# A change to a kernel

A Trainium2 kernel in raw Bass. Each change is traced through the code before it is run; then its result is given, and at the end why.

## The inputs

From the reference program:

~~~python
D_MODEL = 1024
BATCH = 1
SEQ = 512
DEPTH = 2
MEM_LEN = 256
EPS = 1e-6
NEG_INF = -1e30
FORCE_SCORE = 1e4
POOL_WIDTH = D_MODEL // 2
POOL_WINDOWS = (2, 4, 8, 16)
POOL_GROUPS = len(POOL_WINDOWS)
POOL_GROUP_DIM = POOL_WIDTH // POOL_GROUPS
DN_WIDTH = D_MODEL - POOL_WIDTH
DN_HEAD_DIM = 128
DN_HEADS = DN_WIDTH // DN_HEAD_DIM
DN_CONV = 4
DN_CHUNK = 64
A_SIZES = (POOL_WIDTH, DN_WIDTH, DN_WIDTH, DN_WIDTH, DN_WIDTH, DN_HEADS, DN_HEADS)
IN_A_COLS = POOL_WIDTH + 4 * DN_WIDTH + 2 * DN_HEADS
NSA_HEAD_DIM = 64
NSA_HEADS = D_MODEL // NSA_HEAD_DIM
NSA_GROUPS = 4
NSA_REP = NSA_HEADS // NSA_GROUPS
NSA_KV = NSA_GROUPS * NSA_HEAD_DIM
CMP_LEN = 32
CMP_STRIDE = 16
CMP_HIDDEN = 2 * NSA_HEAD_DIM
SLC_LEN = 64
SLC_TOP = 16
WINDOW = 512
NSA_QBLOCK = 32
C_SIZES = (D_MODEL, NSA_KV, NSA_KV, NSA_KV, NSA_KV, NSA_KV, NSA_KV, 3 * NSA_HEADS)
IN_C_COLS = D_MODEL + 6 * NSA_KV + 3 * NSA_HEADS
XA_HEADS = 4
XA_HEAD_DIM = D_MODEL // XA_HEADS
FF_DIM = 4 * D_MODEL
def setup_inputs(seed=0):
    out = dict(first_inputs(seed))
    for name, value in second_inputs(seed + 1).items():
        if name != "x":
            out[name + "_2"] = value
    return out
def setup_inputs(seed=0):
    import zlib
    import numpy as np
    out = dict(_drawn_inputs(seed))
    spreads = {}
    factors = {'c_pe_k': 8.0,
     'xa_ln': 8.0,
     'xa_mem_ln': 4.777,
     'a_q_gain_2': 8.0,
     'a_k_gain_2': 8.0,
     'a_sinks_2': 8.0,
     'b_conv_b_2': 8.0,
     'c_gamma_2': 8.0}
    for name, (base, spread) in spreads.items():
        noise = np.random.default_rng([zlib.crc32(name.encode()), seed]).standard_normal(out[name].shape)
        drawn = base * np.exp(spread * noise) if base else spread * noise
        out[name] = jnp.asarray(drawn.astype(out[name].dtype))
    for name, factor in factors.items():
        out[name] = (out[name] * factor).astype(out[name].dtype)
    return out
~~~

## The kernel

This version passes the check below. Parts that the changes do not touch are left out, as marked.

~~~python
from contextlib import ExitStack
import concourse.bass as bass
from concourse import mybir
F32 = mybir.dt.float32
U32 = mybir.dt.uint32
ALU = mybir.AluOpType
ACT = mybir.ActivationFunctionType
AX = mybir.AxisListType
P = 128
D = 1024
KB = D // P
T1 = 512
META = 16
T2 = T1 + META
# ... lines 15 to 18 left out
NT2 = (T2 + P - 1) // P
# ... lines 20 to 41 left out
LEVELS = [1, 2, 4, 8, 16, 32, 64]
# ... lines 43 to 47 left out
CONST_AT = {}
# ... lines 49 to 58 left out
PARAM_AT = {}
# ... lines 60 to 64 left out
NARROW = {"beta": (0, 4), "alpha": (4, 4), "nsa_gate": (8, 48), "ig": (56, 8), "fg": (64, 8)}
N_NARROW = 72
# ... lines 67 to 71 left out
    before = list(NORM.values())[-1]["group0"] if NORM else 0
# ... lines 73 to 84 left out
_norm("final", 8, 1)
_norm("A0", 8, 1)
_norm("A0_qk", 1, 10)
_norm("B", 8, 1)
_norm("B_h", 2, 8)
_norm("C", 8, 1)
_norm("C_o", 1, 8)
# ... lines 92 to 102 stand in the diff
def normed(name):
    return NORM[name]["group0"] + NORM[name]["groups"]
def rooted(name):
    return NORM[name]["index"] + 1
def spread_before(name):
    return sum(N["groups"] for N in NORM.values() if N["groups"] > 1 and N["index"] < NORM[name]["index"])
# ... lines 109 to 113 left out
def build(nc, x_in, mem_in, meta_in, w_tiles, w_narrow, w_cmp, consts, pick_halves, params, out, stop=None):
    ctx = ExitStack()
    with ctx:
# ... lines 117 to 123 left out
        Z = sb("Z", [P, 32 * T2])
        AUX = sb("AUX", [P, 20 * T2])
# ... lines 126 to 128 left out
        nar = sb("nar", [P, KB, N_NARROW])
# ... lines 130 to 132 left out
        def K(name, a=0, b=None):
            at, w = CONST_AT[name]
            return cst[:, at + a:at + (w if b is None else b)]
        def K2(name, width):
            at = CONST_AT[name][0]
            return cst[:, at:at + width]
        def Q(name, a=0, b=None):
            at, w = PARAM_AT[name]
            return par[:, at + a:at + (w if b is None else b)]
        def blocks(buf, T, at=0, n=None):
# ... lines 143 to 145 left out
        X1, X2 = blocks(xn, T1, 0, 8), blocks(xn, T2, 0, 8)
        A1, A2 = blocks(AUX, T1, 0, 20), blocks(AUX, T2, 0, 20)
# ... lines 148 to 156 left out
        lin_done = sem("lin_done")
# ... lines 158 to 163 left out
        norm_rows = sem("norm_rows")
        xn_whole = sem("xn_whole")
        norm_bc = sem("norm_bc")
        norm_done = sem("norm_done")
        dve_step = sem("dve_step")
        act_step = sem("act_step")
        t_ps = sem("t_ps")
        t_sb = sem("t_sb")
        mile = sem("mile")
# ... lines 173 to 193 left out
        hg_diff, hg_exp, hg_mul, hg_ps, hg_att, hg_end, hg_endexp, hg_k, hg_act = (
            sem(n) for n in ("hg_diff", "hg_exp", "hg_mul", "hg_ps", "hg_att", "hg_end", "hg_endexp", "hg_k", "hg_act"))
        hg_kt, hg_ktsb, hg_o, hg_osb, hg_ds, hg_st = (
            sem(n) for n in ("hg_kt", "hg_ktsb", "hg_o", "hg_osb", "hg_ds", "hg_st"))
        IO_LOADS = 5
        per = {"delta": 24, "mem0": 4, "nsa": 22, "mem1": 4, "win0": 9, "mlstm": 25, "hgrn": 10}
        STEPS_BY = {n: sum(list(per.values())[:i + 1]) for i, n in enumerate(per)}
        SLOPE = [2.0 ** (-8.0 * (h + 1) / 16) for h in range(16)]
        N_S, N_BANK = 4, 3
# ... lines 203 to 221 left out
        gate_rows = AUX[:, 9528:10040]
# ... lines 223 to 225 left out
        def nsa_jobs():
            jobs = []
# ... lines 228 to 255 left out
        def memory_jobs():
            jobs = []
            for h in range(4):
                for i in range(4):
                    q = slice(P * i, P * i + P)
                    jobs.append(dict(nq=P, nk=MEM, scale=1.0 / 16, group=h * 4 + i, first=True, last=True, gate=None,
                                     slope=None, tab=None, sink=None,
                                     scores=[(Z1[:, 2 * h + e, q], xk[:, 2 * h + e, :]) for e in range(2)],
# ... lines 264 to 268 left out
        def window_jobs(layer):
            jobs = []
# ... lines 271 to 292 left out
        for name, jobs in STAGES:
# ... lines 294 to 338 left out
        ML_USES = ["row", "row", "piece"]
# ... lines 340 to 343 left out
        def ml_bank(n, kind="row"):
            at = [i for i, k in enumerate(ML_USES) if k == kind][n - 1]
            return PX[:, at % 2, :]
        def last_of_half(j, c):
            return j == max(J for J, C, _a, _e in ML_PIECES if C == c)
        AC = AUX[:, 0:8 * T2].rearrange("p (h t) -> p h t", h=8)
# ... lines 350 to 352 left out
        kD = [Z[:, hz + T2 * (2 + j):hz + T2 * (3 + j)] for j in range(2)]
        EQ = [Z[:, hz + T2 * (4 + j):hz + T2 * (5 + j)] for j in range(4)]
        h0 = hz + 8 * T2
# ... lines 356 to 361 stand in the diff
            return [(0, 0, T)] if T <= 512 else [(0, 0, T // 2), (1, T // 2, T)]
        def norm_spec(name):
            L = lambda n, i, w=8: [Q(n, w * i + b, w * i + b + 1) for b in range(w)]
            r1b, r2b = [res1[:, b, :] for b in range(8)], [resid[:, b, :] for b in range(8)]
            x1b, x2b = [X1[:, b, :] for b in range(8)], [X2[:, b, :] for b in range(8)]
            if name == "a":
                return r1b, x1b, L("a_ln", 0), 1.0 / D, T1
            if name == "c":
                return r1b, x1b, L("c_ln", 0), 1.0 / D, T1
            if name[:2] in ("xa", "ff"):
                return r1b, x1b if name[:2] == "xa" else [A1[:, 8 + b, :] for b in range(8)], L(name[:2] + "_ln", int(name[2])), 1.0 / D, T1
            if name[:3] == "mem":
                return ([memx[:, b, :] for b in range(8)], [memn[:, b, :] for b in range(8)],
                        L("xa_mem_ln", int(name[3])), 1.0 / D, MEM)
            if name == "final":
                return r1b, r1b, L("final_ln", 0), 1.0 / D, T1
            if name in ("A0", "B", "C", "A1"):
                return r2b, x2b, L("norm_gain", ("A0", "B", "C", "A1").index(name)), 1.0 / D, T2
            if name == "dn_qk":
                bl = [A1[:, b, :] for b in range(8)]
                return bl, bl, [float(P) ** -0.5] * 4 + [1.0] * 4, 1.0, T1
            if name == "dn_o":
                bl = [A1[:, 4 + b, :] for b in range(4)]
                return bl, bl, [Q("o_norm")] * 4, 1.0 / P, T1
            if name in ("A0_qk", "A1_qk"):
                i = int(name[1])
                bl = [Z2[:, b, :] for b in range(10)]
                return bl, bl, [Q("q_gain", i, i + 1)] * 8 + [Q("k_gain", i, i + 1)] * 2, 1.0 / 64, T2
            if name == "B_h":
                bl = [Z2[:, 16 + b, :] for b in range(16)]
                return bl, bl, L("b_h_gain", 0, 16), 1.0 / 256, T2
            if name == "C_o":
                bl = [Z2[:, b, :] for b in range(8)]
                return bl, bl, L("c_o_gain", 0), 1.0 / P, T2
# ... lines 396 to 419 left out
        def lin_src(name):
            T = LIN[name]["T"]
# ... lines 422 to 441 left out
        last_tile = LIN[LAST_LIN[LAYERS[-1]]]["tile0"] + LIN[LAST_LIN[LAYERS[-1]]]["tiles"]
# ... lines 443 to 447 left out
        def factors(name):
            T = norm_spec(name)[-1]
            return std_buf[:, NORM[name]["index"] % 2, 0:T]
        block = ctx.enter_context(nc.Block())
        @block.sync
        def _(sp):
# ... lines 454 to 467 left out
        def _(pe):
            nt = [0]
            def t_step():
                n = nt[0]
                nt[0] += 1
                if n >= 4:
                    pe.wait_ge(t_sb, n - 3)
                return PX[:, n % 4, :]
            def norm(name, ready=()):
                src, dst, gain, inv, T = norm_spec(name)
                N = NORM[name]
                G = N["groups"]
                at = 2 * (N["index"] % 2)
# ... lines 481 to 515 left out
            def linear(name, ready):
                L = LIN[name]
                T, ks = L["T"], L["ks"]
                src = lin_src(name)
# ... lines 520 to 522 left out
                with pe.Fori(0, L["tiles"] // step) as i:
                    for t in range(step):
                        kc = t % ks
                        pe.wait_ge(ring_in[t % 2], (L["tile0"] // 2 + t // 2 + 1) * 16 + i * (8 * step))
# ... lines 527 to 535 left out
            def attention(name):
                jobs, J0, G0 = JOBS[name], job0[name], group0[name]
                pe.wait_ge(t_sb, nt[0])
                def scores(n):
                    job, J = jobs[n], J0 + n
                    if J >= N_BANK:
                        pe.wait_ge(sc_max if TABLED[J - N_BANK] else sc_exp, J - N_BANK + 1)
                    for e, (q, k) in enumerate(job["scores"]):
                        mm = pe.matmul(sc_bank[J % N_BANK][0:job["nq"], 0:job["nk"]], q, k, start=e == 0,
                                       stop=e == len(job["scores"]) - 1)
                    mm.then_inc(sc_ps, 1)
                def turn(n):
                    job, J = jobs[n], J0 + n
                    pe.wait_ge(sc_nrm, J + 1)
                    if J >= N_BANK:
                        pe.wait_ge(pt_sb, J - N_BANK + 1)
                    nq = job["nq"]
                    for c, (k0, kn, _) in enumerate(job["chunks"]):
                        mm = pe.transpose(pt_bank[J % N_BANK][0:kn, P * c:P * c + nq], Sbuf[J % N_S][0:nq, k0:k0 + kn],
                                          ident[0:nq, 0:nq])
                    mm.then_inc(pt_ps, 1)
                def values(n):
                    job, J = jobs[n], J0 + n
                    G = G0 + job["group"]
                    pe.wait_ge(pt_sb, J + 1)
                    if job["first"] and G >= 2:
                        pe.wait_ge(o_done, G - 1)
                    nq = job["nq"]
                    for e in range(len(job["chunks"][0][2])):
                        for c, (k0, kn, v) in enumerate(job["chunks"]):
                            mm = pe.matmul(PL[:, 2 * (G % 2), P * e:P * e + nq], v[e],
                                           PTbuf[J % N_BANK][0:kn, P * c:P * c + nq],
                                           start=job["first"] and c == 0,
# ... lines 569 to 581 stand in the diff
                for name in ("beta", "alpha"):
                    at, w = NARROW[name]
                    ps = t_step()
                    for k in range(KB):
                        mm = pe.matmul(ps[0:w, 0:T1], nar[:, k, at:at + w], X1[:, k, :], start=k == 0, stop=k == KB - 1)
                    mm.then_inc(t_ps, 1)
                pe.wait_ge(mile, 1)
                for g in range(4):
                    ps = t_step()
                    pe.matmul(ps, Q("pool_w", P * g, P * g + P), pool_y[:, g, :], start=True, stop=True).then_inc(t_ps, 1)
                norm("dn_qk")
                pe.wait_ge(norm_done, normed("dn_qk"))
                pe.wait_ge(mile, 2)
                for row in (rb, rg):
                    for h in range(H4):
                        ps = t_step()
                        pe.matmul(ps, K("pick", P * h, P * h + P)[0:4, :], row[0:4, 0:T1], start=True,
                                  stop=True).then_inc(t_ps, 1)
# ... lines 600 to 602 left out
                    mm.then_inc(t_ps, 1)
# ... lines 604 to 675 left out
            def memory(l, before):
# ... lines 677 to 681 left out
                pe.wait_ge(norm_std, rooted(f"xa{l}"))
                pe.wait_ge(psum_free, evacuated(f"xq{l}"))
                for j in range(2):
                    for q in range(2):
# ... lines 686 to 688 left out
                        mm.then_inc(t_ps, 1)
                attention(f"mem{l}")
                linear(f"xo{l}", [(o_done, group0[f"mem{l}"] + 16)])
            def feed_forward(l):
                norm(f"ff{l}")
                linear(f"f1{l}", [(norm_done, normed(f"ff{l}"))])
                linear(f"f2{l}", [(ff_hid, 32 * (l + 1))])
# ... lines 696 to 707 stand in the diff
                    pe.matmul(ps, K("half_swap"), Z1[:, blk, :], start=True, stop=True).then_inc(t_ps, 1)
                pe.wait_ge(t_sb, nt[0])
                pe.wait_ge(cmp_in, 16)
                for x in range(2):
# ... lines 712 to 719 left out
                    mm.then_inc(t_ps, 1)
                for blk in (14, 18):
                    for j in range(4):
                        ps = t_step()
# ... lines 724 to 729 stand in the diff
                        pe.matmul(ps, K("half_swap"), Z1[:, blk + b, :], start=True, stop=True).then_inc(t_ps, 1)
                ps = t_step()
                for i in range(4):
                    mm = pe.transpose(ps[:, 48 * i:48 * i + 48], gate_rows[0:48, P * i:P * i + P], ident[0:48, 0:48])
                mm.then_inc(t_ps, 1)
                ps = t_step()
                pe.matmul(ps[:, 0:124], Q("w2_k"), hid[:, 0, :], start=True, stop=True).then_inc(t_ps, 1)
# ... lines 737 to 739 left out
                mm.then_inc(t_ps, 1)
                attention("nsa")
                linear("c_out", [(o_done, group0["nsa"] + 32)])
            def window(i):
# ... lines 744 to 748 left out
                pe.wait_ge(norm_done, normed(n + "_qk"))
# ... lines 750 to 770 left out
            def mlstm():
# ... lines 772 to 775 left out
                for name in ("ig", "fg"):
                    at, w = NARROW[name]
# ... lines 778 to 818 left out
                def values(h, p):
                    j, c, a, e = ML_PIECES[p]
                    w = min(P, T2 - P * j)
                    if p == 0 and h:
                        pe.wait_ge(ml_sb, h)
                        pe.wait_ge(ml_den, h)
                    pe.wait_ge(ml_p, NP * h + p + 1)
                    o = c * (T2 // 2)
                    pw = Dbuf[h % 2][0:w, Doff[j] + a - P * j:Doff[j] + e - P * j]
                    fl = dict(start=j == 0, stop=last_of_half(j, c))
                    for x in range(2):
                        pe.matmul(PL[:, 2 * x + c, a - o:e - o], vt_b[0:w, j, 256 * h + P * x:256 * h + P * x + P],
                                  pw, **fl)
                    mm = pe.matmul(PX[:, 2 + c, a - o:e - o], K("ones")[0:w, :], pw, **fl)
                    if p == NP - 1:
                        mm.then_inc(ml_acc, 1)
# ... lines 835 to 854 left out
            def hgrn():
# ... lines 856 to 869 left out
                NL = len(LEVELS) + 1
# ... lines 871 to 893 left out
                def output(h, c):
                    if c == 0:
                        pe.wait_ge(hg_att, NL * (h + 1))
                        pe.wait_ge(hg_ktsb, h + 1)
                    w = min(P, T2 - P * c)
                    m = NT2 * h + c
                    if m >= 2:
                        pe.wait_ge(hg_osb, m - 1)
                    o = PL[:, 1 + 2 * (m % 2), 0:w]
                    pe.wait_ge(hg_st, (NT2 - 1) * h + c) if m else None
                    if c:
                        pe.matmul(o, SH[(c - 1) % 2], qA[h % 2][:, P * c:P * c + w], start=True, stop=False)
                    pe.matmul(o, vt_c[0:w, c, P * h:P * h + P], attH[h % 2][0:w, c, 0:w],
                              start=c == 0, stop=True).then_inc(hg_o, 1)
                    if c < NT2 - 1:
                        pe.matmul(PL[:, 2, 0:P], kTt[h % 2][:, c, :], vt_c[:, c, P * h:P * h + P],
                                  start=True, stop=True).then_inc(hg_ds, 1)
# ... lines 911 to 942 left out
        def _(act):
# ... lines 944 to 950 left out
            def t_step():
                n = nt[0]
                nt[0] += 1
                act.wait_ge(t_ps, n + 1)
                return PX[:, n % 4, :]
# ... lines 956 to 961 left out
            def norm(name, ready):
                src, dst, gain, inv, T = norm_spec(name)
                N = NORM[name]
# ... lines 965 to 970 left out
                        act.wait_ge(lin_done, 2 * LIN[host]["tile0"] + 1)
# ... lines 972 to 991 left out
            def gate(name, func):
                L = LIN[name]
                T = L["T"]
                with act.Fori(0, L["tiles"] // 2) as i:
                    for r in range(4):
                        act.wait_ge(lin_done, 2 * L["tile0"] + r + 1 + i * 4)
                        act.wait_ge(gate_done, GATE0[name] + r - 1 + i * 4)
                        act.activation(pair(gate_tmp[:, r % 2, 0:T], T), psb(PL, 2 * (r % 2), T), func).then_inc(psum_free, 1)
            def attention(name):
                jobs, J0 = JOBS[name], job0[name]
                def exps(n):
# ... lines 1003 to 1008 left out
                    if job["tab"] is not None:
                        src, scale = Sbuf[b], -1.0
                    else:
                        src, scale = sc_bank[J % N_BANK], job["scale"]
                        if J >= N_S:
                            act.wait_ge(pt_ps, J - N_S + 1)
                    act.activation(Sbuf[b][0:nq, 0:job["nk"]], src[0:nq, 0:job["nk"]], ACT.Exp, scale=scale,
                                   bias=nm[b][0:nq], accum_out=sm[b][0:nq]).then_inc(sc_exp, 1)
                def turned(n):
                    job, J = jobs[n], J0 + n
                    nq, b = job["nq"], J % N_BANK
                    act.wait_ge(pt_ps, J + 1)
                    if J >= N_BANK:
                        act.wait_ge(pv_done, J - N_BANK + 1)
                    full = [c for c, ch in enumerate(job["chunks"]) if ch[1] == P]
                    rest = [c for c, ch in enumerate(job["chunks"]) if ch[1] < P]
                    parts = ([(0, len(full), P)] if full else []) + [(c, 1, job["chunks"][c][1]) for c in rest]
                    for m, (c, w, kn) in enumerate(parts):
# ... lines 1027 to 1037 stand in the diff
            def delta(ready):
                norm("a", ready)
                for b in range(12):
                    act.wait_ge(conv_done, b + 1)
                    act.activation(A1[:, b, :], A1[:, b, :], ACT.Silu).then_inc(conv_act, 1)
                ps = t_step()
                act.activation(rb[0:4, 0:T1], ps[0:4, 0:T1], ACT.Sigmoid).then_inc(t_sb, 1)
                ps = t_step()
                step(act.activation(r1[0:4, 0:T1], ps[0:4, 0:T1], ACT.Identity, bias=Q("dt_bias")[0:4]))
                act.activation(r2[0:4, 0:T1], ps[0:4, 0:T1], ACT.Abs, bias=Q("dt_bias")[0:4]).then_inc(t_sb, 1)
                act.wait_ge(t_sb, nt[0])
# ... lines 1049 to 1051 left out
                for g in range(4):
                    ps = t_step()
                    act.activation(X1[:, g, :], ps, ACT.Identity, scale=Q("pool_scale", g, g + 1)).then_inc(t_sb, 1)
                norm("dn_qk", [(conv_act, 12)])
                for dstB, dstC in ((betaB, beC), (gcB, gcC)):
                    for h in range(H4):
                        ps = t_step()
                        act.activation(dstB[:, h, :], ps, ACT.Copy).then_inc(t_sb, 1)
                    ps = t_step()
                    act.activation(dstC, ps[:, 0:16].rearrange("p (c h) -> p c h", c=4), ACT.Copy).then_inc(t_sb, 1)
                act.wait_ge(t_sb, nt[0])
# ... lines 1063 to 1077 left out
                for c in range(4):
# ... lines 1079 to 1083 left out
                    act.activation(A1[:, 4:8, P * c:P * c + P], PX[:, 2, :].rearrange("p (h d) -> p h d", h=4),
# ... lines 1085 to 1087 left out
            def memory(l, ready):
                norm(f"mem{l}", ready + [(mem_sem, 16 * (l + 1))])
                norm(f"xa{l}", [])
                for j in range(2):
                    for q in range(2):
                        ps = t_step()
                        act.activation(xvt[:, j, 512 * q:512 * q + 512], ps, ACT.Copy).then_inc(t_sb, 1)
# ... lines 1095 to 1102 stand in the diff
                    ps = t_step()
                    act.activation(two[0:64, x, g, :], Z1[0:64, 8 + b, :], ACT.Copy)
                    act.activation(two[64:128, x, g, 0:T1 - 1], ps[64:128, 1:T1], ACT.Copy)
                    act.activation(two[0:64, x, g + 1, :], ps[0:64, :], ACT.Copy)
                    act.activation(two[64:128, x, g + 1, 0:T1 - 1], Z1[64:128, 8 + b, 1:T1], ACT.Copy).then_inc(t_sb, 1)
                for x in range(2):
                    ps = t_step()
                    step(act.activation(pecol[:, x:x + 1], ps[:, 124:125], ACT.Copy))
                    act.activation(hid[:, x, :], ps[:, 0:124], ACT.Silu, bias=pecol[:, x:x + 1]).then_inc(t_sb, 1)
                act.wait_ge(pads, 1)
                for vp in (vpad_s, vpad_w):
                    for j in range(4):
# ... lines 1115 to 1120 stand in the diff
                        act.activation(Z1[:, blk + b, :], ps, ACT.Copy).then_inc(t_sb, 1)
                ps = t_step()
                step(act.activation(gates, ps[:, 0:192].rearrange("p (i g) -> p i g", i=4), ACT.Copy))
                act.activation(gates[:, 0, 0:46:3], gates[:, 0, 0:46:3], ACT.Identity, scale=K("cmp_any", 0, 1)
                               ).then_inc(t_sb, 1)
                ps = t_step()
                act.activation(ck, ps[:, 0:124], ACT.Copy).then_inc(t_sb, 1)
                ps = t_step()
                act.activation(cvpad[0:NCMP, :, 64:128], ps[0:NCMP, 0:256].rearrange("p (g c) -> p g c", g=4),
                               ACT.Copy).then_inc(t_sb, 1)
                attention("nsa")
            def window(i, ready):
# ... lines 1133 to 1136 left out
                for j in range(NT2):
                    w = min(P, T2 - P * j)
                    ps = t_step()
                    act.activation(vpad_a[0:w, j, :, 64:128], ps[0:w, 0:256].rearrange("p (g c) -> p g c", g=4),
                                   ACT.Copy).then_inc(t_sb, 1)
                for b in range(2):
                    for c, a, e in halves(T2):
                        ps = t_step()
                        act.activation(Z2[:, 28 + b, a:e], ps[:, 0:e - a], ACT.Copy).then_inc(t_sb, 1)
                attention(f"win{i}")
                gate(n + "_z", ACT.Silu)
            def mlstm(ready):
# ... lines 1149 to 1203 left out
            def hgrn(ready):
# ... lines 1205 to 1225 left out
                NL = len(LEVELS)
                def ends(h):
                    act.wait_ge(hg_end, h + 1)
                    act.activation(qA[h % 2][:, P:T2], AC[:, h, P:T2], ACT.Exp)
                    act.activation(kD[h % 2][:, 0:T1], kD[h % 2][:, 0:T1], ACT.Exp).then_inc(hg_endexp, 1)
# ... lines 1231 to 1234 left out
                def output(h, c):
                    w = min(P, T2 - P * c)
                    m = NT2 * h + c
                    act.wait_ge(hg_o, m + 1)
                    act.activation(Z2[:, h, P * c:P * c + w], PL[:, 1 + 2 * (m % 2), 0:w], ACT.Copy).then_inc(hg_osb, 1)
# ... lines 1240 to 1285 left out
        def _(dve):
            own = [0]
            def counted(ins):
                own[0] += 1
                ins.then_inc(dve_step, 1)
# ... lines 1291 to 1295 left out
            def mark(ins):
                ins.then_inc(mile, 1)
                nmile[0] += 1
            def add_squares(name, b):
                N, T = NORM[name], norm_spec(name)[-1]
                dve.wait_ge(norm_sq, N["block0"] + b + 1)
                if b >= 2:
                    dve.wait_ge(norm_sq_used, N["block0"] + b - 1)
                dve.tensor_tensor(acc_buf[:, 0:T], acc_buf[:, 0:T], sq_buf[:, (N["block0"] + b) % 4, 0:T],
# ... lines 1305 to 1313 stand in the diff
                    add_squares(name, 7)
            def norm(name):
                src, dst, gain, inv, T = norm_spec(name)
                N = NORM[name]
                rows = P if N["groups"] == 1 else 20 if "_qk" in name and name[0] == "A" else N["groups"]
                rs = std_buf[0:rows, N["index"] % 2, 0:T]
                if name in PREPARED_IN and PREPARED_IN[name] is None:
                    dve.wait_ge(norm_done, normed("final"))
                    for b in range(8):
                        prepare(name, b)
                dve.wait_ge(norm_std, rooted(name))
# ... lines 1325 to 1331 stand in the diff
                        dve.wait_ge(norm_bc, spread_before(name) + g + 1)
                        rs = psb(PX, 2 * (g % 2), T)
                    for b in range(N["per"]):
                        i = g * N["per"] + b
                        o, x = (dst[i], src[i]) if N["groups"] == 1 else (pair(dst[i], T), pair(src[i], T))
                        ins = dve.scalar_tensor_tensor(o, x, gain[i], rs, ALU.mult, ALU.mult)
                    ins.then_inc(norm_done, 1)
            def from_psum(name, d, ps):
                kind, by = evac(name)[0], SCALED_BY.get(name)
                f = pair(factors(by), LIN[name]["T"]) if by else None
                if kind == "add":
                    ins = dve.tensor_tensor(d, d, ps, ALU.add)
                elif kind == "relu2":
                    ins = dve.scalar_tensor_tensor(d, ps, 0.0, f, ALU.max, ALU.mult)
                elif by:
                    ins = dve.tensor_tensor(d, ps, f, ALU.mult)
# ... lines 1348 to 1350 left out
            def copy_out(name, u):
                L = LIN[name]
                dve.wait_ge(lin_done, 2 * (L["tile0"] + (u // 2) * L["ks"] + L["ks"] - 1) + u % 2 + 1)
# ... lines 1354 to 1367 left out
            def linear(name, first=0):
# ... lines 1369 to 1371 left out
                L = LIN[name]
                kind, dst = evac(name)
# ... lines 1374 to 1377 left out
                    with dve.Fori(first, L["tiles"] // per) as i:
                        for r in range(nu):
                            dve.wait_ge(lin_done, 2 * (L["tile0"] + (r // 2) * ks + ks - 1) + r % 2 + 1 + i * (2 * per))
# ... lines 1381 to 1388 left out
                    with dve.Fori(0, L["tiles"] // per) as i:
# ... lines 1390 to 1393 left out
            def attention(name):
                jobs, J0, G0 = JOBS[name], job0[name], group0[name]
                def bias_max(n):
# ... lines 1397 to 1404 left out
                    src = sc_bank[J % N_BANK][0:nq, 0:nk]
# ... lines 1406 to 1424 left out
                def output(n):
                    job, J = jobs[n], J0 + n
                    if not job["last"]:
                        return
                    G = G0 + job["group"]
                    dve.wait_ge(pv_done, J + 1)
# ... lines 1431 to 1443 stand in the diff
                    ins = dve.scalar_tensor_tensor(d[:, s:T], src[:, 0:T - s], w(3 - s), d[:, s:T], ALU.mult, ALU.add)
                    if s < 3:
                        step(ins)
                ins.then_inc(conv_done, 1)
            def delta():
                norm("a")
                wa, wb = A1[:, 12:16, :], A1[:, 16:20, :]
                def window_sum(lv):
                    src, dst = [(Z1[:, 0:4, :], wa), (wa, wb), (wb, wa), (wa, wb)][lv]
                    g, sh = slice(lv, 4), 1 << lv
                    counted(dve.tensor_copy(dst[:, g, 0:sh], src[:, g, 0:sh]))
                    step(dve.tensor_tensor(dst[:, g, sh:], src[:, g, sh:], src[:, g, 0:T1 - sh], ALU.add))
# ... lines 1456 to 1530 left out
                for c in range(4):
# ... lines 1532 to 1536 left out
                    for h in range(H4):
                        ins = dve.scalar_tensor_tensor(ST[:, h, :], ST[:, h, :], egB[:, h, P * c + P - 1:P * c + P],
# ... lines 1539 to 1563 left out
            def mlstm():
# ... lines 1565 to 1592 left out
                def normalised(h, part):
# ... lines 1594 to 1597 left out
                    else:
# ... lines 1599 to 1603 left out
                        ins = dve.tensor_tensor(o, o, den, ALU.mult)
# ... lines 1605 to 1607 left out
                for h in range(8):
                    D = Dbuf[h % 2]
# ... lines 1610 to 1629 left out
                    ins = dve.scalar_tensor_tensor(pair(den, T2), psb(PX, 2, T2), -1.0, pair(den, T2), ALU.mult, ALU.max)
# ... lines 1631 to 1638 left out
            def hgrn():
# ... lines 1640 to 1656 left out
                def decay_and_key(h):
# ... lines 1658 to 1660 left out
                    dve.tensor_scalar(AC[:, h, :], AC[:, h, :], 1e-19, None, ALU.max).then_inc(hg_diff, 1)
                    step(dve.tensor_scalar(s, s, -1.0, 1.0, ALU.mult, ALU.add))
                    counted(dve.tensor_scalar(s, s, omlb[:, h:h + 1], None, ALU.mult))
                def cumulate(h):
                    dve.wait_ge(hg_exp, h + 1)
                    for c in range(NT2):
                        w = min(P, T2 - P * c)
                        cs = slice(P * c, P * c + w)
                        ins = dve.tensor_tensor_scan(AC[:, h, cs], S2[:, 0, cs], AC[:, h, cs], 0.0, ALU.mult, ALU.add)
                    return ins
                for u in range(LIN["C_in"]["units"]):
# ... lines 1672 to 1676 left out
                    if 12 <= u < 19:
                        counted(cumulate(u - 12))
                    if u == 19:
                        mark(cumulate(7))
# ... lines 1681 to 1710 stand in the diff
                    _, El, Eu = views(L, EQ[n % 4])
                    _, kl, _u = views(L, Z2[:, 8 + h, :])
                    _, _l, qu = views(L, Z2[:, h, :])
                    counted(dve.tensor_tensor(El, El, kl, ALU.mult))
                    dve.tensor_tensor(Eu, Eu, qu, ALU.mult).then_inc(hg_mul, 1)
                def fill(h, v):
                    m = (NL + 1) * h + v
                    dve.wait_ge(hg_ps, m + 1)
                    ps, att = PX[:, 2 * (m % 2), :].rearrange("p (c t) -> p c t", c=4), attH[h % 2]
                    if v == 0:
                        if h >= 2:
                            dve.wait_ge(hg_o, NT2 * (h - 1))
                        counted(dve.tensor_tensor(att[:, 0:4, :], ps, K("ident").rearrange("p (a t) -> p a t", a=1)
                                                  .broadcast_to([P, 4, P]), ALU.mult))
                        dve.tensor_tensor(att[0:META, 4, 0:META], PX[0:META, 2 * (m % 2) + 1, 0:META],
                                          K("ident")[0:META, 0:META], ALU.mult).then_inc(hg_att, 1)
# ... lines 1727 to 1731 left out
                    ins = dve.copy_predicated(att[:, 0:4, :], mk.rearrange("p (a t) -> p a t", a=1)
                                              .broadcast_to([P, 4, P]), ps)
                    if LEVELS[v - 1] < META:
                        counted(ins)
                        ins = dve.copy_predicated(att[0:META, 4, 0:META], mk[0:META, 0:META],
                                                  PX[0:META, 2 * (m % 2) + 1, 0:META])
                    ins.then_inc(hg_att, 1)
                def state(h, c):
                    dve.wait_ge(hg_ds, (NT2 - 1) * h + c + 1)
                    if c == 0:
                        dve.tensor_copy(SH[0], PL[:, 2, 0:P]).then_inc(hg_st, 1)
                    else:
# ... lines 1744 to 1760 stand in the diff
                            if n == NL + 2:
# ... lines 1762 to 1769 stand in the diff
                norm("C_o")
                linear("C_z")
                linear("C_out")
            dve.wait_ge(io_in, 16 * IO_LOADS)
            dve.sem_inc(gate_done, 2)
            for layer in LAYERS:
# ... lines 1776 to 1795 left out
                elif layer == "final":
                    norm("final")
                elif layer in ("win0", "win1"):
                    window(int(layer[3]))
                elif layer == "mlstm":
                    mlstm()
                else:
# ... lines 1803 to 1816 stand in the diff
            if "nsa" in LAYERS:
                pool.wait_ge(norm_rows, rooted("mem0"))
                pool.wait_ge(norm_done, normed("mem0"))
                pool.dma_start(w1, w_cmp).then_inc(cmp_in, 16)
                pool.wait_ge(psum_free, evacuated("f20"))
# ... lines 1822 to 1828 stand in the diff
            for i in range(2):
                if f"win{i}" in LAYERS:
                    if i == 0:
                        pool.wait_ge(norm_done, normed("final"))
                    else:
# ... lines 1834 to 1844 stand in the diff
    c = {}
    c["ident"] = np.eye(P)
# ... lines 1847 to 1873 left out
def kernel(**inputs):
# ... lines 1875 to 1878 left out
    def tiles(w):
# ... lines 1880 to 1928 left out
~~~

## The check

Each version is built for the chip and then run in the instruction-level simulator with its race detector on. The run must end, and the outputs must be finite and agree with the reference within bounds. A version can fail by a data race, a semaphore race, a deadlock, NaN or inf, wrong values, a read of memory that it has not written, or a refusal by the build. The simulator fills memory that was never written with NaN and refuses most reads of bytes that still belong to an earlier tile. The race detector takes semaphore waits and drains, with what follows from them, as order. Queue order serves between TensorE's matmuls and transposes, except in the row-tile case below; on another engine it does not order a compute instruction's write after an earlier compute instruction's read, whatever the distance. It also counts as data races, when nothing orders them, two engines on one PSUM bank and 32-partition quadrant, reads included; two matmuls from different row tiles of one tiling mode into one bank and quadrant; and two Pool instructions in which different Q7 cores both read or both write the same 16 partitions, the cores being counted from each operand's start partition. A wait on an engine's compute instruction covers its earlier compute instructions. Most reads of SBUF or PSUM bytes last written under another tensor's name are refused, padding included.

## Change 1, to the kernel above

~~~diff
--- before.py
+++ after.py
@@ -92,11 +92,11 @@
 _norm("A1", 8, 1)
 _norm("A1_qk", 1, 10)
 PREPARED_IN = {"mem0": "a_out", "xa0": "xv0", "ff0": "xo0", "c": "f20", "mem1": "c_out", "xa1": "xv1", "ff1": "xo1",
-               "A0": None, "B": "A0_out", "C": "B_out", "A1": "C_out"}
+               "final": "f21", "A0": None, "B": "A0_out", "C": "B_out", "A1": "C_out"}
 SCALED_BY = {"xk0": "mem0", "xv0": "mem0", "xq0": "xa0", "f10": "ff0", "c_in": "c", "xk1": "mem1", "xv1": "mem1",
              "xq1": "xa1", "f11": "ff1", "A0_in": "A0", "B_in": "B", "C_in": "C", "A1_in": "A1"}
 LAYER_OF = {"mem0": "mem0", "xa0": "mem0", "ff0": "ff0", "c": "nsa", "mem1": "mem1", "xa1": "mem1", "ff1": "ff1",
-            "A0": "win0", "B": "mlstm", "C": "hgrn", "A1": "win1"}
+            "final": "final", "A0": "win0", "B": "mlstm", "C": "hgrn", "A1": "win1"}
 WHOLE = {"c": "c_in", "A0": "A0_in", "B": "B_in", "C": "C_in", "A1": "A1_in"}
 def whole(name):
     return list(WHOLE).index(name) + 1
@@ -356,6 +356,10 @@
         attH = [Z[:, h0 + 640 * j:h0 + 640 * (j + 1)].rearrange("p (c t) -> p c t", c=5) for j in range(2)]
         kTt = [Z[:, h0 + 1280 + 512 * j:h0 + 1792 + 512 * j].rearrange("p (c t) -> p c t", c=4) for j in range(2)]
         SH = [Z[:, h0 + 2304 + 128 * j:h0 + 2432 + 128 * j] for j in range(2)]
+        def views(L, x):
+            n = (T2 if L < META else T1) // (2 * L)
+            v = x[:, 0:n * 2 * L].rearrange("p (n u l) -> p n u l", u=2, l=L)
+            return n, v[:, :, 0, :], v[:, :, 1, :]
         def psb(Pt, b, T):
             return Pt[:, b, 0:T] if T <= 512 else Pt[:, b:b + 2, 0:T // 2]
         def halves(T):
@@ -569,13 +573,14 @@
                                            stop=job["last"] and c == len(job["chunks"]) - 1)
                     mm.then_inc(pv_done, 1)
                 scores(0)
-                for n in range(len(jobs) + 2):
-                    if n + 1 < len(jobs):
-                        scores(n + 1)
-                    if 1 <= n <= len(jobs):
-                        turn(n - 1)
-                    if n >= 2:
-                        values(n - 2)
+                scores(1)
+                for n in range(len(jobs) + 3):
+                    if n + 2 < len(jobs):
+                        scores(n + 2)
+                    if 2 <= n < len(jobs) + 2:
+                        turn(n - 2)
+                    if n >= 3:
+                        values(n - 3)
             def delta():
                 norm("a")
                 linear("a_in", [(norm_done, normed("a"))])
@@ -696,12 +701,6 @@
             def nsa():
                 norm("c")
                 linear("c_in", [(norm_done, normed("c"))])
-                at, w = NARROW["nsa_gate"]
-                ps = t_step()
-                pe.wait_ge(xn_whole, whole("c"))
-                for k in range(KB):
-                    mm = pe.matmul(ps[0:w, 0:T1], nar[:, k, at:at + w], X1[:, k, :], start=k == 0, stop=k == KB - 1)
-                mm.then_inc(t_ps, 1)
                 pe.wait_ge(psum_free, evacuated("c_in"))
                 for blk in (8, 9, 10, 11):
                     ps = t_step()
@@ -724,6 +723,12 @@
                         for b in range(2):
                             mm = pe.transpose(ps[:, P * b:P * b + P], Z1[:, blk + b, P * j:P * j + P], ident)
                         mm.then_inc(t_ps, 1)
+                at, w = NARROW["nsa_gate"]
+                ps = t_step()
+                pe.wait_ge(xn_whole, whole("c"))
+                for k in range(KB):
+                    mm = pe.matmul(ps[0:w, 0:T1], nar[:, k, at:at + w], X1[:, k, :], start=k == 0, stop=k == KB - 1)
+                mm.then_inc(t_ps, 1)
                 for blk in (12, 16):
                     for b in range(2):
                         ps = t_step()
@@ -1027,11 +1032,11 @@
                         v = lambda x: x[0:kn, P * c:P * (c + w)].rearrange("p (c q) -> p c q", c=w)[:, :, 0:nq]
                         ins = act.activation(v(PTbuf[b]), v(pt_bank[b]), ACT.Copy)
                     ins.then_inc(pt_sb, 1)
-                for n in range(len(jobs) + 1):
+                for n in range(len(jobs) + 2):
                     if n < len(jobs):
                         exps(n)
-                    if n >= 1:
-                        turned(n - 1)
+                    if n >= 2:
+                        turned(n - 2)
             def mark(ins):
                 ins.then_inc(amile, 1)
                 am[0] += 1
@@ -1095,8 +1100,6 @@
                 attention(f"mem{l}")
             def nsa(ready):
                 norm("c", ready)
-                ps = t_step()
-                act.activation(gate_rows[0:48, :], ps[0:48, :], ACT.Sigmoid).then_inc(t_sb, 1)
                 act.wait_ge(psum_free, evacuated("c_in"))
                 for b in range(4):
                     x, g = b // 2, 2 * (b % 2)
@@ -1115,6 +1118,8 @@
                         ps = t_step()
                         act.activation(vp[:, j, :, 64:128], ps[:, 0:256].rearrange("p (g c) -> p g c", g=4),
                                        ACT.Copy).then_inc(t_sb, 1)
+                ps = t_step()
+                act.activation(gate_rows[0:48, :], ps[0:48, :], ACT.Sigmoid).then_inc(t_sb, 1)
                 for blk in (14, 18):
                     for b in range(2):
                         ps = t_step()
@@ -1305,9 +1310,10 @@
                                   ALU.add).then_inc(norm_sq_used, 1)
             def prepare(name, b):
                 src, dst, gain, inv, T = norm_spec(name)
-                ins = dve.tensor_scalar(dst[b], src[b], gain[b], None, ALU.mult)
-                if b == 7:
-                    ins.then_inc(norm_done, 1)
+                if name != "final":
+                    ins = dve.tensor_scalar(dst[b], src[b], gain[b], None, ALU.mult)
+                    if b == 7:
+                        ins.then_inc(norm_done, 1)
                 if b >= 2:
                     add_squares(name, b - 1)
                 if b == 7:
@@ -1325,7 +1331,7 @@
                 dve.reciprocal(rs, rs).then_inc(norm_rows, 1)
                 if N["groups"] == 1:
                     dve.wait_ge(norm_rows, rooted(name))
-                if name in PREPARED_IN:
+                if name in PREPARED_IN and name != "final":
                     return
                 for g in range(N["groups"]):
                     if N["groups"] > 1:
@@ -1431,13 +1437,13 @@
                     for e, o in enumerate(job["outs"]):
                         ins = dve.tensor_copy(o, PL[:, 2 * (G % 2), P * e:P * e + job["nq"]])
                     ins.then_inc(o_done, 1)
-                for n in range(len(jobs) + 3):
+                for n in range(len(jobs) + 4):
                     if n < len(jobs):
                         bias_max(n)
                     if 1 <= n <= len(jobs):
                         normalise(n - 1)
-                    if n >= 3:
-                        output(n - 3)
+                    if n >= 4:
+                        output(n - 4)
             def conv(src, d, w, T):
                 step(dve.tensor_scalar(d, src, w(3), None, ALU.mult))
                 for s in range(1, 4):
@@ -1681,30 +1687,10 @@
                 dve.wait_ge(mile, 7)
                 dve.wait_ge(t_sb, STEPS_BY["hgrn"])
                 NL = len(LEVELS)
-                def ends(h):
-                    if h >= 2:
-                        dve.wait_ge(hg_kt, h - 1)
-                        dve.wait_ge(hg_o, NT2 * (h - 1))
-                    A = AC[:, h, 0:T1].rearrange("p (c t) -> p c t", t=P)
-                    dve.tensor_tensor(kD[h % 2][:, 0:T1].rearrange("p (c t) -> p c t", t=P),
-                                      A[:, :, P - 1:P].broadcast_to([P, 4, P]), A, ALU.subtract).then_inc(hg_end, 1)
                 def decayed_ends(h):
                     dve.wait_ge(hg_endexp, h + 1)
                     counted(dve.tensor_tensor(qA[h % 2][:, P:T2], qA[h % 2][:, P:T2], Z2[:, h, P:T2], ALU.mult))
                     dve.tensor_tensor(kD[h % 2][:, 0:T1], kD[h % 2][:, 0:T1], Z2[:, 8 + h, 0:T1], ALU.mult).then_inc(hg_k, 1)
-                def views(L, x):
-                    n = (T2 if L < META else T1) // (2 * L)
-                    v = x[:, 0:n * 2 * L].rearrange("p (n u l) -> p n u l", u=2, l=L)
-                    return n, v[:, :, 0, :], v[:, :, 1, :]
-                def diff(n):
-                    h, L = n // NL, LEVELS[n % NL]
-                    if n >= 4:
-                        dve.wait_ge(hg_ps, (NL + 1) * ((n - 4) // NL) + (n - 4) % NL + 2)
-                    cnt, Al, Au = views(L, AC[:, h, :])
-                    _, El, Eu = views(L, EQ[n % 4])
-                    m = Al[:, :, L - 1:L].broadcast_to([P, cnt, L])
-                    counted(dve.tensor_tensor(El, m, Al, ALU.subtract))
-                    dve.tensor_tensor(Eu, Au, m, ALU.subtract).then_inc(hg_diff, 1)
                 def times(n):
                     h, L = n // NL, LEVELS[n % NL]
                     dve.wait_ge(hg_exp, 8 + n + 1)
@@ -1744,17 +1730,12 @@
                         dve.wait_ge(hg_st, (NT2 - 1) * h + c)
                         dve.scalar_tensor_tensor(SH[c % 2], SH[(c - 1) % 2], eA[:, h, c:c + 1], PL[:, 2, 0:P],
                                                  ALU.mult, ALU.add).then_inc(hg_st, 1)
-                ends(0)
-                diff(0)
-                diff(1)
                 for h in range(8):
                     for v in range(1, NL + 1):
                         n = NL * h + v - 1
                         if v == 1 and h:
                             fill(h - 1, NL)
                         times(n)
-                        if n + 2 < NL * 8:
-                            diff(n + 2)
                         if v == 1:
                             decayed_ends(h)
                         if h and 3 <= v < 2 + NT2:
@@ -1762,8 +1743,6 @@
                                 dve.wait_ge(amile, 7)
                             state(h - 1, v - 3)
                         fill(h, v - 1)
-                        if v == NL and h < 7:
-                            ends(h + 1)
                 fill(7, NL)
                 for c in range(NT2 - 1):
                     state(7, c)
@@ -1803,14 +1782,42 @@
                     hgrn()
         @block.gpsimd
         def _(pool):
-            def finish_norm(name):
+            def finish_norm(name, b):
                 L = LIN[WHOLE[name]]
-                dst = norm_spec(name)[1]
-                pool.wait_ge(lin_done, 2 * (L["tile0"] + L["tiles"]))
-                pool.wait_ge(norm_rows, rooted(name))
-                for d in dst:
-                    ins = pool.tensor_tensor(d, d, factors(name), ALU.mult)
-                ins.then_inc(xn_whole, 1)
+                if b == 0:
+                    pool.wait_ge(lin_done, 2 * (L["tile0"] + L["tiles"]))
+                    pool.wait_ge(norm_rows, rooted(name))
+                d = norm_spec(name)[1][b]
+                ins = pool.tensor_tensor(d, d, factors(name), ALU.mult)
+                if b == 7:
+                    ins.then_inc(xn_whole, 1)
+            def hgrn():
+                NL = len(LEVELS)
+                def ends(h):
+                    if h >= 2:
+                        pool.wait_ge(hg_kt, h - 1)
+                        pool.wait_ge(hg_o, NT2 * (h - 1))
+                    A = AC[:, h, 0:T1].rearrange("p (c t) -> p c t", t=P)
+                    pool.tensor_tensor(kD[h % 2][:, 0:T1].rearrange("p (c t) -> p c t", t=P),
+                                      A[:, :, P - 1:P].broadcast_to([P, 4, P]), A, ALU.subtract).then_inc(hg_end, 1)
+                def diff(n):
+                    h, L = n // NL, LEVELS[n % NL]
+                    if n >= 4:
+                        pool.wait_ge(hg_ps, (NL + 1) * ((n - 4) // NL) + (n - 4) % NL + 2)
+                    cnt, Al, Au = views(L, AC[:, h, :])
+                    _, El, Eu = views(L, EQ[n % 4])
+                    m = Al[:, :, L - 1:L].broadcast_to([P, cnt, L])
+                    pool.tensor_tensor(El, m, Al, ALU.subtract)
+                    pool.tensor_tensor(Eu, Au, m, ALU.subtract).then_inc(hg_diff, 1)
+                pool.wait_ge(mile, 7)
+                pool.wait_ge(t_sb, STEPS_BY["hgrn"])
+                ends(0)
+                for n in range(NL * 8):
+                    diff(n)
+                    if n % NL == 4 and n // NL < 7:
+                        ends(n // NL + 1)
+                    if n % NL == 5:
+                        finish_norm("C", n // NL)
             if "mem0" in LAYERS:
                 pool.wait_ge(mile, 4)
                 pool.dma_start(memx, mem_in).then_inc(mem_sem, 16)
@@ -1822,7 +1829,8 @@
                 nc.gpsimd.memset(vpad_s, 0.0)
                 nc.gpsimd.memset(vpad_w, 0.0)
                 nc.gpsimd.memset(cvpad, 0.0).then_inc(pads, 1)
-                finish_norm("c")
+                for b in range(8):
+                    finish_norm("c", b)
             if "mem1" in LAYERS:
                 pool.wait_ge(o_done, group0["nsa"] + 32)
                 pool.dma_start(memx, mem_in).then_inc(mem_sem, 16)
@@ -1834,11 +1842,13 @@
                         pool.wait_ge(psum_free, evacuated("C_out"))
                     pool.dma_start(pick64, pick_halves).then_inc(pick_in, 16)
                     nc.gpsimd.memset(vpad_a, 0.0).then_inc(pads, 1)
-                    finish_norm(f"A{i}")
+                    for b in range(8):
+                        finish_norm(f"A{i}", b)
                 if i == 0 and "mlstm" in LAYERS:
-                    finish_norm("B")
+                    for b in range(8):
+                        finish_norm("B", b)
                 if i == 0 and "hgrn" in LAYERS:
-                    finish_norm("C")
+                    hgrn()
 def _constants():
     import numpy as np
     p = np.arange(P)
~~~

### Trace

1. Hunks.
 - `PREPARED_IN`/`LAYER_OF` gain `"final"`, hosted by `f21`.
 - `views` moves to shared scope.
 - PE attention: scores run two jobs ahead, `turn(n - 2)`, `values(n - 3)`; touches sc_bank, pt_bank, PL, Sbuf, PTbuf.
 - PE and ACT: the nsa gate t_step moves after the eight value transposes; touches gate_rows, t_ps, t_sb, X1.
 - ACT attention: `turned(n - 2)`. DVE attention: `output(n - 4)`.
 - `prepare`/`norm` on DVE: no pre-scaling for `final`.
 - DVE hgrn loses `ends` and `diff`; Pool gains them (kD, EQ, AC, hg_end, hg_diff), interleaved with `finish_norm("C", b)` on X2.
 - `finish_norm` becomes per block.

2. Attention: can the deeper skew deadlock? PE trip n does scores(n+2), turn(n-2), values(n-3). scores(n+2) needs sc_exp or sc_max of job n-1. ACT reaches exps(n-1) after turned(n-4), which needs turn(n-4) from PE trip n-2: earlier. DVE output(n-4) needs values(n-4) from PE trip n-1; that trip needs sc_exp(n-2) and sc_nrm(n-3), both produced by DVE and ACT before DVE trip n's output. values(m) with a new group waits `o_done, G - 1`, at most output(m-2) in DVE trip m+2, whose bias_max(m+2) uses scores issued in PE trip m. values(m) is in PE trip m+3. Closed.

3. Attention tails and slots. For L jobs: PE n ends at L+2, so values reaches L-1, and turn reaches L-1 at n = L+1. ACT ends at L+1 with turned(L-1); DVE ends at L+3 with output(L-1). Slot reuse remains guarded by the same waits: sc_bank by J-3, pt_bank by `pt_sb, J - N_BANK + 1`, PTbuf by `pv_done, J - N_BANK + 1`, Sbuf (untabled) by `pt_ps, J - N_S + 1`. The first two scores calls come after `pe.wait_ge(t_sb, nt[0])`.

4. `final` in f21. prepare b = 2..7 adds squares 1..6, then `add_squares(name, 7)`; only the multiplication is skipped. norm_done is no longer raised there, but `norm` does not return early for `final` and raises it once after eight in-place multiplies, so `normed("final")` stays one group. Those writes follow `norm_std`, hence ACT's square reads. The ACT hosted branch is mostly left out; nothing printed contradicts it.

5. nsa gate. On PE the step follows 4 swaps, 2 hidden-layer steps and 8 transposes: index 14 of the stage. On ACT it follows 4, 2 and 8 as well. Is gate_rows written before PE transposes it? Four half_swap steps intervene, so the transpose is five steps after the gate. t_step waits `t_sb >= n - 3`, meaning steps through n-4 are done, one past the gate. Closed. The total of 22 is unchanged.

6. Pool operand legality and order. `diff` and `ends` touch AC, EQ and kD, all SBUF; the Trainium skill (GPSIMD Engine Reference) bars Pool only from PSUM. All operands start at partition 0, so each core keeps its own partitions. AC is written by DVE's cumulate; Pool waits `mile, 7`, which the DVE also used after `mark(cumulate(7))`. EQ reuse waits hg_ps for job n-4: (8)h + level + 2.

7. hg_diff now has two incrementers. DVE raises it 8 times in decay_and_key, before mile 7; Pool raises it only after waiting for mile 7. cumulate(7) waits `hg_exp, h + 1` = 8, so the first eight are consumed by then. The increments are ordered; no semaphore race follows.

8. Does Pool's new order leave progress possible? NT2 = (528 + 127) // 128 = 5 and NL = 7. Pool issues ends(0), diff(0)..diff(4), then at n = 4 ends(1), which has no wait because h < 2. diff(5), finish_norm C block 0, diff(6)..diff(10) follow, as hg_ps advances. At n = 11, 11 % 7 = 4, so after diff(11) comes ends(2).

9. ends(2) waits `hg_kt, 1` and `pool.wait_ge(hg_o, NT2 * (h - 1))` = 5. hg_o is raised once per output(h, c), so value 5 needs output(0, 4). That PE call has m = 4 and waits `hg_st, (NT2 - 1) * h + c` = 4. state raises hg_st once per c, c = 0..3, so value 4 needs state(0, 3).

10. Where is state(0, 3) on DVE? The loop calls `state(h - 1, v - 3)` for 3 <= v < 7 with h = 1, so c = 3 falls at v = 6, n = 7 + 6 - 1 = 12. In that trip `times(n)` precedes the state call. times(12) reaches, through `hg_exp, 8 + n + 1` = 21, the exponentials of EQ[0] for job 12. Those need diff(12), the 21st hg_diff. ACT's wait line is left out, but the data it exponentiates is exactly what diff(12) writes, and the counters match 8 + n + 1.

11. Pool issues diff(12) only after ends(2) passes its wait. The chain is: ends(2) on Pool waits output(0, 4) on PE; that waits state(0, 3) on DVE; that sits behind times(12); that waits ACT's exp of diff(12); that sits behind ends(2) on Pool. A cycle.

12. Could it be escaped? Before the change diff ran on DVE and `ends(h + 1)` came at v == NL, after state(h-1, 3), so hg_o could reach 5. Now only diff up to 11 is done, which admits times through v = 5 and states through c = 2, so hg_st stops at 3 and hg_o at 4. The c = 4 product truly uses SH[1] written by state c = 3. No other printed line raises hg_st or hg_o.

13. finish_norm("C", b): blocks at n = 5, 12, ..., 54 cover 0..7. It would be in order, since lin_done of C_in is already complete; block 1 at n = 12 is never reached.

14. Weighing: the attention skew, the gate move, `final` and hg_diff close on printed lines. The cycle at ends(2) is met on every schedule, since each link is program order or a semaphore wait. The forecast is a hang in the hgrn stage, with Pool at ends(2) and DVE at times(12).

Verdict before the run: it deadlocks (chance of passing: 3 in 100).

### Result

The version deadlocked.

~~~text
DeadlockException: Deadlock detected!
simulate(): machine quiescent with 47 timeline(s) still parked — deadlock:
  core 0 I-11303: parked on SemWait { wait: SyncWait { sync_type: semaphore, id: 166, ant_name: Some("hg_diff"), wait_mode: sem_ge_imm, wait_value: Some(21), wait_reg: None }, receive_overhead_ns: 8 }
  core 0 I-17422: parked on SemWait { wait: SyncWait { sync_type: semaphore, id: 167, ant_name: Some("hg_exp"), wait_mode: sem_ge_imm, wait_value: Some(21), wait_reg: None }, receive_overhead_ns: 7 }
[cut]
~~~

## Trying a fix

Steps 9 to 11 found this. I-17422 waits `hg_exp` at 21, which is `times(12)`; I-11303 waits `hg_diff` at 21, raised only by `diff(12)`, held behind `ends(2)`. The rest is cut. A repair restores the old order, `diff(8)` before `ends(1)`, `diff(15)` before `ends(2)`.

~~~diff
--- before.py
+++ after.py
@@ -1815,6 +1815,6 @@
                 for n in range(NL * 8):
                     diff(n)
-                    if n % NL == 4 and n // NL < 7:
-                        ends(n // NL + 1)
+                    if n % NL == 1 and n >= NL:
+                        ends(n // NL)
                     if n % NL == 5:
                         finish_norm("C", n // NL)
~~~

`ends(h)` for h = 1..7 now follows `diff(7h + 1)`, exactly the relative order that one DVE queue had, so `diff` and `ends` with unchanged waits add no new cycle; `ends(2)` comes after `diff(15)`. The calls still number eight. The risk left is what the hang hid: orderings once given by the DVE queue, and the late `xn_whole`, whose readers are partly left out. The printed reuse waits cover EQ and kD, so a pass is likely. Chance of passing: 85 in 100.

The patched version passed the check.

The run confirms that the cycle is gone and that no further fault shows in the simulator; the patched version was not run on a chip. The patch cures the fault by placement alone and keeps `diff` and `ends` on Pool. It gives up the earlier issue of `ends`, which now follows two diffs of its own head. The other hunks passed together with it, and none was tested alone.

## Why change 1 failed

Each engine issues in order, so a semaphore wait also holds back everything queued behind it; a wait whose increment depends on such a later instruction cannot end. In the change `ends(2)` stands before `diff(12)` in Pool's queue. In the passing kernel DVE called `ends(h + 1)` at `v == NL`, after the `state(h - 1, c)` calls of the same `h`. A chip would hang too (not run); the Trainium skill's page Debugging Trainium Hangs names unsatisfiable semaphore waits as a usual cause.

The trace in hindsight. The forecast was right, and steps 9 to 11 decided it. Step 10 inferred ScalarE's wait on `hg_diff`, whose line is left out; the parked wait fits that inference, though the printed message names no engine. Step 4 relied on a left-out hosted branch. Step 13's "lin_done of C_in is already complete" rested on left-out lines too. ScalarE's wait at 21 implies that `diff(11)` had finished, so Pool had passed block 0 of `finish_norm` at n = 5; that shows that its wait on `lin_done` ended, not that the count was complete beforehand. The parked waits of Pool and TensorE are not in the printed part of the message, and TensorE's order around `output` is left out, so the place where TensorE stands stays unconfirmed. The pass of the patched version, which differs from the failing one only in the placement of `ends`, supports the closures of steps 2 to 7 in the simulator.

To carry over. When work moves to another engine's in-order queue, list for each blocking wait there what must run on other engines to satisfy it, and check that none of that needs an instruction queued behind the wait.
